# A change to a kernel

A Trainium2 kernel in raw Bass. Each change is traced through the code before it is run; then its result is given, and at the end why.

## The inputs

From the reference program:

~~~python
D_MODEL = 1024
BATCH = 1
SEQ = 512
DEPTH = 2
CHUNK = 64
N_META = 16
D_FF = 2816
N_BRANCH = 3
BRANCH_W = 512
RW_HEADS = 8
RW_HEAD = 64
RW_LORA_W = 64
RW_LORA_A = 64
RW_LORA_G = 128
RW_COLS = 3 * BRANCH_W + RW_LORA_W + RW_LORA_A + RW_LORA_G
RW_GN_EPS = 64e-5
ML_HEADS = 4
ML_HEAD = 128
ML_CONV = 4
ML_CHUNK = 64
ML_COLS = 4 * BRANCH_W + 2 * ML_HEADS
DSA_HEADS = 8
DSA_HEAD = 64
DSA_LATENT = 128
IDX_HEADS = 8
IDX_HEAD = 64
TOPK_MAX = 256
QBLOCK = 128
DSA_COLS = BRANCH_W + DSA_LATENT + IDX_HEADS * IDX_HEAD + IDX_HEAD + IDX_HEADS
GATE_COLS = N_BRANCH * D_MODEL
N_IN = RW_COLS + ML_COLS + DSA_COLS + GATE_COLS
NORM_EPS = 1e-6
kernel_name = "hybrid_rwkv7_mlstm_dsa_macaron_encoder"
_drawn_inputs = setup_inputs
def setup_inputs(seed: int = 0) -> dict:
    key = jax.random.key(seed)
    ks = iter(jax.random.split(key, 32))
    f32 = jnp.float32
    def nrm(shape, scale):
        return jax.random.normal(next(ks), shape, f32) * scale
    return {
        "x": nrm((BATCH, SEQ, D_MODEL), 1.0),
        "meta_tokens": nrm((N_META, D_MODEL), 1.0),
        "norm_gain": 1.0 + nrm((DEPTH, 6, D_MODEL), 0.02),
        "ffn_w_in": nrm((DEPTH, 2, D_MODEL, 2 * D_FF), D_MODEL ** -0.5),
        "ffn_w_out": nrm((DEPTH, 2, D_FF, D_MODEL), D_FF ** -0.5),
        "w_in": nrm((DEPTH, D_MODEL, N_IN), D_MODEL ** -0.5),
        "rw_mu": jax.random.uniform(next(ks), (DEPTH, RW_COLS), f32),
        "rw_w0": jnp.linspace(-6.5, -1.5, BRANCH_W, dtype=f32) + nrm((DEPTH, BRANCH_W), 0.1),
        "rw_w_up": nrm((DEPTH, RW_LORA_W, BRANCH_W), RW_LORA_W ** -0.5),
        "rw_a0": nrm((DEPTH, BRANCH_W), 0.1),
        "rw_a_up": nrm((DEPTH, RW_LORA_A, BRANCH_W), RW_LORA_A ** -0.5),
        "rw_g_up": nrm((DEPTH, RW_LORA_G, BRANCH_W), RW_LORA_G ** -0.5),
        "rw_k_k": 0.85 + nrm((DEPTH, BRANCH_W), 0.02),
        "rw_k_a": 1.0 + nrm((DEPTH, BRANCH_W), 0.02),
        "rw_r_k": nrm((DEPTH, RW_HEADS, RW_HEAD), 0.1),
        "rw_gn_gain": 1.0 + nrm((DEPTH, BRANCH_W), 0.02),
        "rw_gn_bias": nrm((DEPTH, BRANCH_W), 0.02),
        "ml_conv_w": nrm((DEPTH, ML_CONV, 2 * BRANCH_W), ML_CONV ** -0.5),
        "ml_conv_b": nrm((DEPTH, 2 * BRANCH_W), 0.02),
        "ml_i_bias": nrm((DEPTH, ML_HEADS), 0.1),
        "ml_f_bias": jnp.linspace(3.0, 6.0, ML_HEADS, dtype=f32) + nrm((DEPTH, ML_HEADS), 0.1),
        "ml_norm_gain": 1.0 + nrm((DEPTH, BRANCH_W), 0.02),
        "dsa_kv_norm": 1.0 + nrm((DEPTH, DSA_LATENT), 0.02),
        "dsa_w_uk": nrm((DEPTH, DSA_HEADS, DSA_HEAD, DSA_LATENT), DSA_HEAD ** -0.5),
        "dsa_w_uv": nrm((DEPTH, DSA_HEADS, DSA_LATENT, DSA_HEAD), DSA_LATENT ** -0.5),
        "w_branch": nrm((DEPTH, N_BRANCH, BRANCH_W, D_MODEL), BRANCH_W ** -0.5),
        "w_out": nrm((DEPTH, D_MODEL, D_MODEL), D_MODEL ** -0.5),
    }
def setup_inputs(seed=0):
    import zlib
    import numpy as np
    out = dict(_drawn_inputs(seed))
    spreads = {}
    factors = {'rw_k_k': 3.073,
     'rw_gn_gain': 2.938,
     'ml_conv_b': 2.812,
     'ml_i_bias': 64.0,
     'ml_norm_gain': 2.836,
     'dsa_kv_norm': 3.766}
    for name, (base, spread) in spreads.items():
        noise = np.random.default_rng([zlib.crc32(name.encode()), seed]).standard_normal(out[name].shape)
        drawn = base * np.exp(spread * noise) if base else spread * noise
        out[name] = __import__('jax').numpy.asarray(drawn.astype(out[name].dtype))
    for name, factor in factors.items():
        out[name] = (out[name] * factor).astype(out[name].dtype)
    return out
~~~

## The kernel

This version passes the check below. Parts that the changes do not touch are left out, as marked.

~~~python
import math
from contextlib import ExitStack
import numpy as np
import concourse.bass as bass
from concourse import mybir
F32 = mybir.dt.float32
F32R = mybir.dt.float32r
ALU = mybir.AluOpType
ACT = mybir.ActivationFunctionType
AX = mybir.AxisListType.X
ds = bass.ds
P = 128
D_MODEL, SEQ, N_META, DEPTH, D_FF = 1024, 512, 16, 2, 2816
T = SEQ + N_META
H2 = T // 2
KD = D_MODEL // P
# ... lines 17 to 32 left out
G_NORM, G_CONVW, G_CONVB, G_MU, G_W0, G_A0, G_KK, G_KA, G_RK, G_GG, G_GB, G_MLN, G_KVN = (
    0, 48, 80, 88, 102, 106, 110, 114, 118, 122, 126, 130, 134)
G_END = 135
# ... lines 36 to 42 left out
ST_ = [(s, min(P, T - s)) for s in range(0, T, P)]
class Cut:
    def __init__(self, t0):
        self.t0 = t0
# ... lines 47 to 51 left out
WHOLE, TOKENS = Cut(0), Cut(N_META)
# ... lines 53 to 66 left out
def build_program(nc, x, meta_tokens, norm_gain, ffn_w_in, ffn_w_out, w_in, rw_mu, rw_w0, rw_w_up,
# ... lines 68 to 71 left out
    with ctx:
# ... lines 73 to 77 left out
        def S(name):
            if name not in named:
                if len(named) == len(signals):
                    signals.append(sem(f"signal{len(signals)}"))
                named[name] = signals[len(named)]
            return named[name]
        def sb(stack, name, shape, dt=F32, side="left"):
            names[name] = names.get(name, 0) + 1
            return stack.enter_context(nc.sbuf_tensor(f"{name}_{names[name]}", shape, dt, side=side))
        PS = ctx.enter_context(nc.psum_tensor("PS", [P, 8, 512], F32))
# ... lines 88 to 92 left out
        ident = sb(ctx, "ident", [P, P])
# ... lines 94 to 98 left out
        prm = sb(ctx, "prm", [P, G_END])
# ... lines 100 to 153 left out
        class Params:
# ... lines 155 to 183 left out
            def out(self, v, bank):
                v.wait_ge(S("params_turned"), 1)
                nc.vector.tensor_copy(prm[:], bank[:, 0:G_END]).then_inc(S("params"), 1)
        def phase_start(st):
            xt = sb(st, "xt", [P, 5, D_MODEL])
            firstp = Params(st)
            with nc.Block() as block:
# ... lines 191 to 197 left out
                def _(g):
# ... lines 199 to 202 left out
                    g.sem_inc(S("ident"), 1)
# ... lines 204 to 231 left out
                def _(pe):
                    pe.wait_ge(S("ident"), 1)
# ... lines 234 to 259 left out
        class Lead:
            def __init__(self, st, ring, pre, banks, later):
                self.ring, self.pre, self.later = ring, pre, later
                self.rq = sb(st, "rq", [P, 2, 8])
# ... lines 264 to 267 left out
            def gain(self, k):
                return prm[:, self.pre + k:self.pre + k + 1]
            def root(self, act, x):
                act.wait_ge(S("recip"), x + 1)
                nc.scalar.activation(self.rq[:, x], self.rq[:, x], ACT.Sqrt).then_inc(S("rsqrt"), 1)
            def scalar(self, act, between=None):
                nc.scalar.activation(self.rq[:, 0], ones[:, 0:8], ACT.Sqrt).then_inc(S("table"), 1)
# ... lines 275 to 279 left out
                for k in range(KD):
                    act.wait_ge(S("h_new"), k + 1)
                    if self.later:
                        nc.scalar.activation(uh[:, k], h[:, k], ACT.Copy, scale=self.gain(k)).then_inc(S("u_high"), 1)
                    if k >= 2:
                        act.wait_ge(S("h_summed"), k - 1)
                    nc.scalar.activation(self.ring[k % 2], h[:, k], ACT.Square).then_inc(S("squares"), 1)
# ... lines 287 to 291 left out
                else:
                    self.root(act, 1)
                    for k in range(KD):
                        act.wait_ge(S("normed"), k + 1)
                        nc.scalar.activation(uh[:, k], self.ring[k % 4], ACT.Copy).then_inc(S("u_high"), 1)
# ... lines 297 to 305 left out
            def occupy(self, pe, count):
                for _ in range(count):
                    nc.tensor.matmul(self.idle, ones[:], ones[:], start=True, stop=True)
# ... lines 309 to 313 left out
            def tensor_square(self, pe, k):
                pe.wait_ge(S("squares"), k + 1)
                if not self.later:
                    token_square_sums(self.bank, self.ring[k % 2], k == 0, k == KD - 1).then_inc(S("h_summed"), 1)
# ... lines 318 to 323 left out
            def factor(self, v, own, x):
                full = len(ST_) - 1
                m = ST_[full][1]
                rq = self.rq[:, x]
# ... lines 328 to 331 left out
                nc.vector.reciprocal(rq, rq).then_inc(S("recip"), 1)
            def vector(self, v):
# ... lines 334 to 354 left out
                if self.later:
                    own(nc.vector.tensor_scalar(halves(rs[:]), self.wide_sums, 1.0 / D_MODEL, EPS, ALU.mult, ALU.add))
                    v.sem_inc(S("sums_read"), 1)
# ... lines 358 to 361 left out
                def subtract(k):
                    v.wait_ge(S("u_high"), k + 1)
                    nc.vector.tensor_tensor(ul[:, k], self.ring[k % 4], uh[:, k].bitcast(F32), ALU.subtract
                                            ).then_inc(S("u_low"), 1)
                for k in range(KD):
                    if k >= 4:
                        v.wait_ge(S("u_low"), k - 3)
                    nc.vector.scalar_tensor_tensor(out=self.ring[k % 4], in0=h[:, k], scalar=self.gain(k),
# ... lines 370 to 386 left out
        class Out:
            def __init__(self, st, gain, scale, done, cut):
                self.gs = sb(st, "gs", [P, KD])
                self.gain, self.scale, self.done, self.cut = gain, scale, done, cut
            def gains(self, v):
                nc.vector.tensor_scalar(self.gs[:], prm[:, self.gain:self.gain + KD], self.scale, None, ALU.mult
# ... lines 393 to 414 left out
        def phase_ffn(hh, hl, l, which, pre, gain, cut):
            with ExitStack() as st:
# ... lines 417 to 427 left out
                out = Out(st, gain, 0.5, S("unit_done"), cut)
                lead = Lead(st, [hid[:, 0], hid[:, 1]], pre, (6, 4, 0), True)
                nextp = Params(st) if which and l + 1 < DEPTH else None
                with nc.Block() as block:
                    @block.sync
                    def _(sp):
# ... lines 434 to 438 left out
                        for n, (t, k0) in enumerate(first):
# ... lines 440 to 463 left out
                    def _(pe):
# ... lines 465 to 496 left out
                        pe.wait_ge(S("sums_read"), 1)
# ... lines 498 to 521 left out
                        if not nextp:
                            lead.occupy(pe, 5)
# ... lines 524 to 586 left out
                            v.wait_ge(S("gs"), 1)
                            nextp.out(v, PS[:, 0])
            clear()
# ... lines 590 to 596 stand in the diff
            yl = sb(st, "y_low", [P, 4, T], F32R)
            part = sb(st, "part", [P, 2, T])
            high_of = (y0[0], yh, y0[0])
            low_of = (y0[1], yl, y0[1])
            wv = w_in[ds(l, 1)].rearrange("a (k p) n -> p (a k) n", p=P)
# ... lines 602 to 607 stand in the diff
                    if made(s, m) >= 0:
                        units += [("g", s, m, 0), ("g", s, m, 4)]
                    units += [("b", s, m, 0)]
            units += [("o", 0, m, k0) for m in range(KD) for k0 in (0, 4)]
            NU = len(units)
            at_unit = {u: i for i, u in enumerate(units)}
# ... lines 614 to 617 left out
            out = Out(st, gain, 1.0, done, cut)
            with nc.Block() as block:
                @block.sync
                def _(sp):
                    for u, (kind, s, m, k0) in enumerate(units):
# ... lines 623 to 637 left out
                def _(act):
# ... lines 639 to 642 left out
                    def y_high(s, k):
                        if s == 2:
                            act.wait_ge(done, at_unit["b", 0, KD - 1, 0] + 1)
                        nc.scalar.activation(high_of[s][:, k, cut.t0:T], y_of[s][:, k, cut.t0:T], ACT.Copy
                                             ).then_inc(S("y_high"), 1)
                    def gate(s, m):
# ... lines 649 to 651 left out
                        nc.scalar.activation(cut.of(vg[:, n % 4]), gate_ps(n), ACT.Sigmoid).then_inc(act_evac, 1)
                    for u in range(NU + R):
                        if R <= u < NU:
                            high(u)
                        if u < KD:
                            nc.scalar.activation(gates[:, u, cut.t0:T], gates[:, u, cut.t0:T], ACT.Sigmoid).then_inc(S("first_gate"), 1)
                        elif u < KD + EARLY:
                            x = vg[:, u - KD, cut.t0:T]
                            nc.scalar.activation(x, x, ACT.Sigmoid).then_inc(S("first_gate"), 1)
                        if u < R:
                            continue
                        kind, s, m, k0 = units[u - R]
# ... lines 664 to 674 stand in the diff
                        n, q = made(s, m), s * KD + m
                        if kind == "g":
                            if k0 == 0 and n >= 2:
# ... lines 678 to 683 left out
                        else:
# ... lines 685 to 691 left out
                            dst, x, high_, low_, nk = PS[:, 2 * (m % 4):2 * (m % 4) + cut.a, 0:cut.n], k0, mh, ml, KD
# ... lines 693 to 706 left out
                def _(v):
                    own = Chain(v, dve_own)
                    tt = nc.vector.tensor_tensor
                    def y_low(s, k):
# ... lines 711 to 716 stand in the diff
                        v.wait_ge(S("first_gate"), m + 1)
                        tt(cut.of(gates[:, m]), branch_ps(m), cut.of(gates[:, m]), ALU.mult).then_inc(S("multiplied"), 1)
                        if 1 <= m < 5:
                            y_low(1, m - 1)
                    for s in (1, 2):
                        for m in range(KD):
                            n, q = made(s, m), s * KD + m
                            x = gates[:, m, cut.t0:T]
# ... lines 725 to 729 left out
                            factor = vg[:, m % 4]
                            tt(cut.of(part[:, q % 2]), branch_ps(q), cut.of(factor), ALU.mult
                               ).then_inc(S("multiplied"), 1)
                            v.wait_ge(S("multiplied"), q + 1)
                            own(tt(x, x, part[:, q % 2, cut.t0:T], ALU.add))
                            if s == 1 and 1 <= m < 5:
                                y_low(2, m - 1)
                            if s == 2:
                                own(nc.vector.tensor_copy(mh[:, m, cut.t0:T], x))
                                tt(ml[:, m, cut.t0:T], x, mh[:, m, cut.t0:T].bitcast(F32), ALU.subtract).then_inc(S("mixture"), 1)
                    out.add(v)
        def phase_end(st):
            ot = sb(st, "ot", [P, 4, D_MODEL])
            with nc.Block() as block:
                @block.tensor
                def _(pe):
                    for j in range(4):
                        for q in range(2):
# ... lines 748 to 750 left out
                            for f in range(4):
                                last = nc.tensor.transpose(PS[:, n % 4, f * P:(f + 1) * P],
                                                           h[:, 4 * q + f, N_META + j * P:N_META + (j + 1) * P],
                                                           ident[:])
# ... lines 755 to 767 left out
        def phase_rwkv(pj, pj_dsa, tok, y_of, l, st):
            s1, s2, s3, s4 = (sb(st, f"rw_s{i}", [P, 4, T]) for i in range(4))
            gup = sb(st, "gup", [P, BW])
            rq = sb(st, "rw_rq", [P, 8 * len(ST_)])
# ... lines 772 to 775 left out
            wide = sb(early, "wide", [P, 4, len(ST_), P])
            def widen(wide, name):
                for m in range(4):
                    nc.vector.tensor_copy(
                        wide[:, m].rearrange("p j (b n) -> p j b n", b=2),
                        rq[:].rearrange("p (j c) -> p j c", c=8)[:, :, 2 * m:2 * m + 2].unsqueeze(3)
                        .broadcast_to([P, len(ST_), 2, 64])).then_inc(S(name), 1)
            per_parity = half_ones[:].rearrange("p (a b) -> p a b", b=64)[:, :, 0]
            r_, k_, v_ = pj[:, T_R:T_R + 4], pj[:, T_K:T_K + 4], pj[:, T_V:T_V + 4]
            yb, a_, kh = y_of
            fl = lambda t: t.rearrange("p a n -> p (a n)")
            col = lambda c, m: prm[:, c + m:c + m + 1]
# ... lines 788 to 796 left out
            lead = Lead(early, [s4[:, 0], s4[:, 1]], G_NORM + 2 * KD, (0, 2, 6), True)
# ... lines 798 to 806 left out
            with nc.Block() as block:
# ... lines 808 to 824 left out
                def _(v):
                    own = Chain(v, dve_own)
                    nc.vector.tensor_scalar(omm[:], prm[:, G_MU:G_MU + 14], -1.0, 1.0, ALU.mult, ALU.add
                                            ).then_inc(S("omm"), 1)
                    own(nc.vector.tensor_scalar(omka[:], prm[:, G_KA:G_KA + 4], -1.0, 1.0, ALU.mult, ALU.add))
                    lead.vector(v)
                    own(nc.vector.memset(rq[:], 1.0))
# ... lines 832 to 844 left out
                    def mix(i):
# ... lines 846 to 848 left out
                        own(nc.vector.scalar_tensor_tensor(
                            out=pj[:, t, 1:T], in0=raw[:, i % RAW, 0:T - 1], scalar=col(G_MU, t), in1=pj[:, t, 1:T],
# ... lines 851 to 866 left out
                    own(token_sums_out(rq, 2, 1e-24, 0.0, ALU.max, ALU.add))
                    nc.vector.reciprocal(rq[:], rq[:]).then_inc(S("kappa_recip"), 1)
# ... lines 869 to 890 left out
                    ends = full(s2)[:, :, :, CH - 1:CH].broadcast_to([P, 4, NFULL, CH])
                    last_end = s2[:, :, T - 1:T].broadcast_to([P, 4, T - NFULL * CH])
# ... lines 893 to 903 left out
                def _(act):
                    def sigmoid(i):
# ... lines 906 to 908 left out
                        nc.scalar.activation(halves(dst), slot(i), ACT.Sigmoid, bias=col(c, m)
# ... lines 910 to 912 left out
                    def copied(i):
                        t = ORDER[i]
                        act.wait_ge(S("d_out"), i + 1)
                        nc.scalar.activation(pj[:, t], raw[:, i % RAW], ACT.Copy, scale=omm[:, t:t + 1]
                                             ).then_inc(S("copied"), 1)
                    def after(given):
                        if given % KD == 0 and given <= KD * nrw:
                            copied(given // KD - 1)
                        dense.after(act, given, False)
                    def first_high(act, k):
                        if k in (None, 0, 1):
                            dense.after(act, 0, False, {None: 2, 0: 3, 1: 4}[k])
                        if k in (5, 6, 7):
                            dense.after(act, 4 * (k - 4), False)
# ... lines 927 to 929 left out
                    after(16)
                    act.wait_ge(S("mixed"), 1)
                    nc.scalar.activation(th[64:P], pj[64:P, T_WA], ACT.Copy)
                    nc.scalar.activation(th[0:64], pj[0:64, T_WA], ACT.Tanh).then_inc(S("th"), 1)
                    for given in range(20, 44, 4):
                        after(given)
                    after(44)
                    sigmoid(0)
                    sigmoid(1)
                    after(48)
                    sigmoid(2)
                    sigmoid(3)
                    after(52)
                    sigmoid(4)
                    sigmoid(5)
                    after(56)
                    sigmoid(6)
                    sigmoid(7)
                    after(60)
                    act.wait_ge(S("mixed"), 6)
                    nc.scalar.activation(pj[:, T_G], pj[:, T_G], ACT.Sigmoid)
                    after(64)
                    act.wait_ge(S("kappa"), 4)
                    nc.scalar.activation(s4[:], kh, ACT.Square).then_inc(S("kappa_squares"), 1)
                    after(68)
                    after(72)
# ... lines 956 to 964 left out
                    nc.scalar.activation(rq[:], rq[:], ACT.Sqrt).then_inc(S("kappa_rsqrt"), 1)
# ... lines 966 to 970 left out
                def _(pe):
# ... lines 972 to 992 left out
                    pe.wait_ge(S("sums_read"), 1)
# ... lines 994 to 1038 left out
            with nc.Block() as block:
# ... lines 1040 to 1045 left out
                def _(v):
                    tt = nc.vector.tensor_tensor
                    nc.vector.memset(state[:, 0], 0.0).then_inc(S("state"), 1)
                    for g in range(NG + 1):
                        p = g - 1
                        if g < NG:
# ... lines 1052 to 1055 left out
                            tt(below[:], near_ps[:, :, 1],
                               masks[:, 2].unsqueeze(1).broadcast_to([P, 4, 64]), ALU.mult).then_inc(S("below"), 1)
                            v.wait_ge(S("near"), g + 1)
                            tt(za[:], near[:, :, 0], eye2[:].unsqueeze(1).broadcast_to([P, 4, 64]), ALU.add).then_inc(S("first_factor"), 1)
# ... lines 1060 to 1074 left out
                        if g and LEN[p] == CH:
                            v.wait_ge(S("doubled"), g)
                            v.wait_ge(S("x0"), g)
                            tt(x1[:], xps, x0[:], ALU.add).then_inc(S("x1"), 1)
                        if g < NG:
                            v.wait_ge(S("fourth_made"), 2 * g + 2)
                            v.wait_ge(S("first_factor"), g + 1)
                            tt(zb[:], zps, za[:], ALU.add).then_inc(S("second_factor"), 1)
                        if g and LEN[p] == CH:
                            v.wait_ge(S("solved"), g)
                            v.wait_ge(S("x1"), g)
                            tt(x2[:], xps, x1[:], ALU.add).then_inc(S("x2"), 1)
                        if g < NG:
                            v.wait_ge(S("eighth_made"), g + 1)
                            v.wait_ge(S("second_factor"), g + 1)
                            tt(za[:], zps, zb[:], ALU.add).then_inc(S("third_factor"), 1)
                        if g and g < NG:
                            v.wait_ge(S("state_made"), g)
                            v.wait_ge(S("faded"), g)
                            tt(state[:, g % 2], sps, faded[:], ALU.add).then_inc(S("state"), 1)
                        if g < NG:
                            v.wait_ge(S("inverse_made"), g + 1)
                            v.wait_ge(S("third_factor"), g + 1)
                            tt(inv[:], zps, za[:], ALU.add).then_inc(S("inverse"), 1)
# ... lines 1099 to 1341 left out
            with nc.Block() as block:
# ... lines 1343 to 1346 left out
                def _(v):
# ... lines 1348 to 1365 left out
                    def gated(m):
                        v.wait_ge(S("joined"), m + 1)
                        v.wait_ge(S("gates"), m + 1)
# ... lines 1369 to 1380 left out
                    nc.vector.reciprocal(rq[:], rq[:]).then_inc(S("var_recip"), 1)
# ... lines 1382 to 1393 left out
                def _(act):
# ... lines 1395 to 1398 left out
                    nc.scalar.activation(rq[:], rq[:], ACT.Sqrt).then_inc(S("var_rsqrt"), 1)
                @block.tensor
                def _(pe):
# ... lines 1402 to 1424 left out
                    def gates(m):
# ... lines 1426 to 1448 left out
        class Dense:
# ... lines 1450 to 1546 left out
            def after(self, act, given, whole=True, upto=None):
# ... lines 1548 to 1556 left out
        def phase_dsa(pj, tok, of_ml, y_of, l, st):
# ... lines 1558 to 1593 left out
            with nc.Block() as block:
# ... lines 1595 to 1604 left out
                def _(pe):
                    def index(j, hd):
# ... lines 1607 to 1612 left out
                        for k0, k1 in spans(t0 + n):
                            last = nc.tensor.matmul(flat(2 * q)[0:n, k0:k1], pj[QI + hd // 2][b:b + 64, t0:t0 + n],
                                                    pj[KI][b:b + 64, k0:k1], start=True, stop=True)
                        last.then_inc(S("index"), 1)
                    def logits(j, hd):
# ... lines 1618 to 1623 left out
                        for k0, k1 in spans(t0 + n):
                            last = nc.tensor.matmul(flat(2 * q)[0:n, k0:k1], qlat[:, hd, t0:t0 + n],
                                                    pj[CKV][:, k0:k1], start=True, stop=True)
                        last.then_inc(S("logits"), 1)
                    def turn(j, hd):
# ... lines 1629 to 1633 left out
                        for m in list(range(1, j + 1)) + [0]:
# ... lines 1635 to 1638 left out
                            last = nc.tensor.transpose(dst, lg[0:n, e % 3, k0:k0 + kn], ident[0:n, 0:n])
# ... lines 1640 to 1660 left out
                    for hd in range(H):
# ... lines 1662 to 1664 left out
                        for a in range(2):
                            last = nc.tensor.matmul(PS[:, 2 * m + a, 0:H2], wuk[b:b + 64, hd // 2],
                                                    pj[Q0 + hd // 2][b:b + 64, a * H2:(a + 1) * H2],
# ... lines 1668 to 1672 left out
                    for j, (t0, n) in enumerate(QT):
                        nc.tensor.matmul(PS[0:n, j], pj[CKV][:, t0:t0 + n], wuv[:].rearrange("p a d -> p (a d)"),
# ... lines 1675 to 1679 left out
                    for j, (t0, n) in enumerate(QT):
# ... lines 1681 to 1700 left out
                def _(act):
# ... lines 1702 to 1735 left out
                    def values_out(j, a):
                        t0, n = QT[j]
                        act.wait_ge(S("value_made"), j * H // 2 + a + 1)
                        nc.scalar.activation(y_of[2][:, a, t0:t0 + n], PS[:, 5, 0:n], ACT.Copy).then_inc(S("y"), 1)
# ... lines 1740 to 1742 left out
                    for hd in range(H):
# ... lines 1744 to 1747 left out
                        if hd == 3:
                            dense.after(act, 0)
                    dense.after(act, START[0])
                    for j, (t0, n) in enumerate(QT):
                        if j + 1 < NQ:
                            if j == 0:
                                relus(0, 0)
                                relus(0, 1)
                                dense.after(act, START[0] + START[1])
# ... lines 1757 to 1760 left out
                            else:
                                dense.after(act, sum(START))
# ... lines 1763 to 1767 left out
                        for hd in range(H):
# ... lines 1769 to 1775 left out
                            dense.after(act, given_after[j * H + hd])
# ... lines 1777 to 1780 left out
                def _(v):
# ... lines 1782 to 1805 left out
                    nc.vector.scalar_tensor_tensor(out=ckv, in0=ckv, scalar=prm[:, G_KVN:G_KVN + 1], in1=rs[:],
                                                   op0=ALU.mult, op1=ALU.mult).then_inc(S("ckv"), 1)
                    dense.lows(v, dense.RING)
                    for j, (t0, n) in enumerate(QT):
                        own(nc.vector.tensor_scalar(wi[0:n, j], tok[0:n, j, 0:H], 512.0 ** -0.5, None, ALU.mult))
                    own(nc.vector.memset(bias[:, 0, 0:N_META], 0.0))
                    for j, (t0, n) in enumerate(QT):
# ... lines 1813 to 1815 left out
                    for j, (t0, n) in enumerate(QT):
# ... lines 1817 to 1851 left out
                        if more:
                            nk1 = sum(QT[j + 1])
                            b1 = bias[:, (j + 1) % 2]
# ... lines 1855 to 1861 stand in the diff
            cv0 = sb(st, "cv0", [P, T])
            vt = sb(st, "vt", [P, NS, BW])
            weights = sb(st, "weights", [P, T])
# ... lines 1865 to 1868 left out
            one4 = ones[0:4, 0:1].broadcast_to([4, T])
# ... lines 1870 to 1872 left out
            ss = sb(st, "ss", [P, 2, T])
            tmp4, bsum, msum = nmb[0:4, H - 1], ss[0:4, 1], ss[0:4, 0]
            den, floor = (sb(st, n, [P, 4 * len(ST_)]) for n in ("den", "floor"))
# ... lines 1876 to 1882 stand in the diff
                cut.of(gates[:, EARLY + t] if t < KD - EARLY else vg[:, t - (KD - EARLY)]), ps, ACT.Copy)
            dense = Dense(st, w_in[ds(l, 1)].rearrange("a (k p) n -> p (a k) n", p=P),
                          [((0, C_GATE + P * (EARLY + t), P),) for t in range(KD)], put, (6, 2, 6, 2, 6, 6, 6, 6), ring=ring, ahead=branch_blocks(l)[0:4], cut=cut)
# ... lines 1886 to 1893 left out
            OUT_FIRST, OUT_REST = PS[:, 3, 0:P], (PS[:, 4], PS[:, 5])
            SCORE_BANK = (0, 2, 0, 1, 2)
            sums = lambda hd: OUT_REST[hd % 2][:, 0:4 * NS]
# ... lines 1897 to 1903 stand in the diff
            def score_out(i, j0, j1):
                return (flat(0)[:, SHIFT + j0:SHIFT + j1] if i == 0 else
                        PS[:, SCORE_BANK[i], j0 - P:j1 - P])
            def value_out(hd, j0, j1):
                return OUT_FIRST[:, j0:j1] if j1 <= P else OUT_REST[hd % 2][:, j0 - P + 112:j1 - P + 112]
            with nc.Block() as block:
                @block.sync
                def _(sp):
                    for c, src in enumerate((ml_i_bias, ml_f_bias)):
# ... lines 1913 to 1916 left out
                def _(pe):
                    def scores(e):
                        hd, i = steps[e]
                        s0, n = ST_[i]
# ... lines 1921 to 1928 left out
                    def values(e):
                        hd, i = steps[e]
                        s0, n = ST_[i]
# ... lines 1932 to 1934 left out
                        if i == 0 and hd >= 2:
                            pe.wait_ge(S("sums_read"), hd - 1)
# ... lines 1937 to 1941 left out
                    def column_sums(dst, src, hd, name):
                        for j, (t0, n) in enumerate(ST_):
# ... lines 1944 to 1952 left out
                    def occupy(count):
                        for _ in range(count):
                            nc.tensor.matmul(PS[:, 6, 0:P], ones[:], ones[:], start=True, stop=True,
                                             skip_group_check=True)
                    def spread_factor(hd):
                        pe.wait_ge(S("factor"), hd + 1)
                        for j, (t0, n) in enumerate(ST_):
                            last = nc.tensor.matmul(flat(H_SPREAD[hd])[:, t0:t0 + n],
                                                    rq[0:n, 4 * j + hd:4 * j + hd + 1].broadcast_to([n, P]),
                                                    ident[0:n, 0:n], start=True, stop=True)
                        last.then_inc(S("h_spread"), 1)
                    for g in range(2):
                        for j, (t0, n) in enumerate(QT):
                            b, c = (1, 0) if j == 4 else (0, t0)
                            last = nc.tensor.transpose(PS[0:4, 2 * g + b, c:c + n], tok[0:n, j, 8 + 4 * g:12 + 4 * g],
                                                       ident[0:n, 0:n])
                    last.then_inc(S("gates_turned"), 1)
                    for j, (t0, n) in enumerate(ST_):
                        if j >= 4:
                            pe.wait_ge(S("v_out"), j - 3)
                        for m in range(4):
                            last = nc.tensor.transpose(PS[0:n, 4 + j % 4, m * P:(m + 1) * P],
                                                       vg[:, m, t0:t0 + n], ident[:])
                        last.then_inc(S("v_turned"), 1)
                    pe.wait_ge(S("v_out"), 4)
                    occupy(10)
# ... lines 1979 to 1982 left out
                    for j, (t0, n) in enumerate(ST_):
                        last = nc.tensor.transpose(PS[0:n, 0, 4 * j:4 * j + 4], tmp4[:, t0:t0 + n], ident[0:4, 0:4])
# ... lines 1985 to 2004 left out
                    for j, (t0, n) in enumerate(ST_):
                        last = nc.tensor.transpose(PS[0:n, 3, 4 * j:4 * j + 4], bsum[:, t0:t0 + n], ident[0:4, 0:4])
# ... lines 2007 to 2009 left out
                    for e, (hd, i) in enumerate(steps):
# ... lines 2011 to 2020 left out
                    spread_factor(0)
                    dense.blocks(pe, TAIL // 2)
                    square_sums(H - 1)
                    spread_factor(1)
# ... lines 2025 to 2033 stand in the diff
                    own(g.memset(triangle[:], 0.0))
                    g.affine_select(out=triangle[:], in_=triangle[:], compare_op=ALU.is_ge, fill=NEG, base=0,
                                    pattern=[[1, P]], channel_multiplier=-1).then_inc(S("triangle"), 1)
                    for u in range(dense.units):
                        dense.low(g, u)
                    for u in range(dense.units, dense.all_units - 1):
# ... lines 2040 to 2045 stand in the diff
                @block.vector
                def _(v):
                    own = Chain(v, dve_own)
                    tt = nc.vector.tensor_tensor
                    def convolve(m):
                        w, dst = tile(m), convolved(m)
                        own(nc.vector.tensor_scalar(
                            dst, pj[:, m], prm[:, G_CONVW + 24 + w:G_CONVW + 25 + w],
                            prm[:, G_CONVB + w:G_CONVB + w + 1], ALU.mult, ALU.add))
                        for back in (1, 2, 3):
                            c = G_CONVW + 8 * (3 - back) + w
                            own(nc.vector.scalar_tensor_tensor(
                                out=dst[:, back:T], in0=pj[:, m, 0:T - back], scalar=prm[:, c:c + 1],
# ... lines 2059 to 2083 left out
                    for j, (t0, n) in enumerate(ST_):
# ... lines 2085 to 2087 left out
                    for t in (den, floor, rq):
# ... lines 2089 to 2091 left out
                    def decay(e):
                        hd, i = steps[e]
                        s0, n = ST_[i]
# ... lines 2095 to 2110 left out
                    def read_sums(hd):
# ... lines 2112 to 2114 left out
                        both(rq, hsums(hd), hd)
                        v.sem_inc(S("sums_read"), 1)
                    def normalizer(first, last):
                        d, f, r = (t[:].rearrange("p (j h) -> p j h", h=H)[:, :, first:last] for t in (den, floor, rq))
                        own(tt(f, f, d, ALU.max))
                        own(nc.vector.tensor_scalar(d, d, -1.0, None, ALU.mult))
                        own(tt(d, f, d, ALU.max))
                        own(nc.vector.reciprocal(d, d))
                        own(nc.vector.tensor_scalar(r, r, 1.0 / P, None, ALU.mult))
                        own(tt(r, r, d, ALU.mult))
                        own(tt(r, r, d, ALU.mult))
                        own(nc.vector.tensor_scalar(r, r, EPS, None, ALU.add))
                        own(nc.vector.reciprocal(r, r))
                        v.sem_inc(S("h_recip"), 1)
                    def factor(hd):
                        r = rq[:, hd::4]
                        tt(r, r, den[:, hd::4], ALU.mult).then_inc(S("factor"), 1)
                    def normalized(hd):
# ... lines 2133 to 2139 stand in the diff
                    v.wait_ge(S("triangle"), 1)
                    decay(0)
                    decay(1)
# ... lines 2143 to 2146 left out
                    for e, (hd, i) in enumerate(steps):
                        if e + 2 < len(steps):
                            decay(e + 2)
                        s0, n = ST_[i]
# ... lines 2151 to 2157 left out
                        if i:
# ... lines 2159 to 2161 left out
                            tt(total, total, ss[0:n, e % 2, s0:T], ALU.add
# ... lines 2163 to 2170 left out
                    normalized(0)
                    read_sums(H - 1)
                    normalizer(H - 1, H)
# ... lines 2174 to 2181 stand in the diff
                    def v_out(j):
                        n = ST_[j][1]
                        act.wait_ge(S("v_turned"), j + 1)
# ... lines 2185 to 2190 left out
                    dense.after(act, 0, upto=1)
                    act.wait_ge(S("gates_in"), 1)
                    own(nc.scalar.activation(msum[:], gf[:], ACT.Abs))
                    own(nc.scalar.activation(msum[:], msum[:], ACT.Exp, scale=-1.0))
                    own(nc.scalar.activation(msum[:], msum[:], ACT.Ln, bias=1.0))
                    act.sem_inc(S("softplus"), 1)
                    dense.after(act, 0)
                    dense.after(act, 4)
                    nc.scalar.activation(pj[:, MO:MO + 4], pj[:, MO:MO + 4], ACT.Sigmoid).then_inc(S("o_gate"), 1)
                    dense.after(act, 8)
                    dense.after(act, 12)
                    act.wait_ge(S("floor_log"), 1)
                    nc.scalar.activation(bsum, bsum, ACT.Exp).then_inc(S("floor_exp"), 1)
                    dense.after(act, 16)
# ... lines 2205 to 2207 left out
                    for m in range(8):
                        if m < 6:
                            dense.after(act, 20 + 4 * m)
                        silu(m)
                    def first_out(hd):
                        act.wait_ge(S("summed"), NS * hd + 1)
                        nc.scalar.activation(hy[:, hd, 0:P], OUT_FIRST, ACT.Copy).then_inc(S("first_out"), 1)
                    def sums_out(hd):
                        act.wait_ge(S("summed"), NS * (hd + 1))
                        nc.scalar.activation(hy[:, hd, P:T], value_out(hd, P, T), ACT.Copy).then_inc(S("sums_out"), 1)
                        act.wait_ge(S("first_out"), hd + 1)
                        act.wait_ge(S("sums_out"), hd + 1)
                        nc.scalar.activation(hq(hd), hy[:, hd], ACT.Square).then_inc(S("h_squares"), 1)
                    def root(first, last, count):
                        act.wait_ge(S("h_recip"), count)
                        r = rq[:].rearrange("p (j h) -> p j h", h=H)[:, :, first:last]
                        nc.scalar.activation(r, r, ACT.Sqrt).then_inc(S("h_rsqrt"), 1)
                    for e, (hd, i) in enumerate(steps):
                        s0, n = ST_[i]
# ... lines 2227 to 2239 left out
                        if e:
                            dense.after(act, given[e - 1], upto=dense.units)
# ... lines 2242 to 2244 left out
                    dense.after(act, given[-1])
                    for k in range(4):
                        nc.scalar.activation(y0[0][:, k, cut.t0:T], y_of[0][:, k, cut.t0:T], ACT.Copy
                                             ).then_inc(S("y_high"), 1)
                    dense.after(act, KD * dense.tiles)
# ... lines 2250 to 2255 left out
        for l in range(DEPTH):
            after = WHOLE if l + 1 < DEPTH else TOKENS
            def ffn(which, gain, cut):
                with ExitStack() as st:
                    hh = sb(st, "hidden_high", [P, KF, T], F32R)
                    hl = sb(st, "hidden_low", [P, KF, T], F32R)
                    phase_ffn(hh, hl, l, which, G_NORM + KD * 4 * which, gain, cut)
            ffn(0, G_NORM + KD, WHOLE)
            with ExitStack() as outer:
                y_dsa = sb(outer, "y_dsa", [P, 4, T])
                y_of = (fo[:, 0:4], fo[:, 4:8], y_dsa[:])
                tok = sb(outer, "tok", [P, 5, 16], side="right")
                gates = sb(outer, "gates", [P, KD, T])
                with ExitStack() as late:
                    with ExitStack() as front:
                        kv = sb(front, "kv_dsa", [P, 2, T])
                        pj_dsa = ([gates[:, t] for t in range(4)] + [kv[:, 0]] + [gates[:, 4 + t] for t in range(4)] +
                                  [kv[:, 1]])
                        with ExitStack() as st:
                            pj = sb(st, "pj_rw", [P, 14, T])
                            phase_rwkv(pj, pj_dsa, tok, y_of, l, st)
                            clear()
                        vg = sb(outer, "vg", [P, EARLY, T], side="right")
                        pj_ml = sb(late, "pj_ml", [P, 12, T], side="right")
                        of_ml = ([pj_ml[:, 2 * t] for t in range(4)] + [pj_ml[:, 2 * t + 1] for t in range(4)] +
                                 [vg[:, t] for t in range(4)] +
                                 [pj_ml[:, 8 + t] for t in range(4)])
                        with ExitStack() as st:
                            phase_dsa(pj_dsa, tok, of_ml, y_of, l, st)
                        clear()
# ... lines 2286 to 2301 stand in the diff
        run(phase_end)
_INS = ["x", "meta_tokens", "norm_gain", "ffn_w_in", "ffn_w_out", "w_in", "rw_mu", "rw_w0", "rw_w_up", "rw_a0",
        "rw_a_up", "rw_g_up", "rw_k_k", "rw_k_a", "rw_r_k", "rw_gn_gain", "rw_gn_bias", "ml_conv_w", "ml_conv_b",
# ... lines 2305 to 2318 left out
~~~

## The check

Each version is built for the chip and then run in the instruction-level simulator with its race detector on. The run must end, and the outputs must be finite and agree with the reference within bounds. A version can fail by a data race, a semaphore race, a deadlock, NaN or inf, wrong values, a read of memory that it has not written, or a refusal by the build. The simulator fills memory that was never written with NaN and refuses most reads of bytes that still belong to an earlier tile. The race detector takes semaphore waits and drains, with what follows from them, as order. Queue order serves between TensorE's matmuls and transposes, except in the row-tile case below; on another engine it does not order a compute instruction's write after an earlier compute instruction's read, whatever the distance. It also counts as data races, when nothing orders them, two engines on one PSUM bank and 32-partition quadrant, reads included; two matmuls from different row tiles of one tiling mode into one bank and quadrant; and two Pool instructions in which different Q7 cores both read or both write the same 16 partitions, the cores being counted from each operand's start partition. A wait on an engine's compute instruction covers its earlier compute instructions. Most reads of SBUF or PSUM bytes last written under another tensor's name are refused, padding included.

## Change 1, to the kernel above

~~~diff
--- before.py
+++ after.py
@@ -590,7 +590,7 @@
         def branch_blocks(l):
             wb = w_branch[ds(l, 1)].rearrange("a g (k p) n -> p (a g k) n", p=P)
             return [wb[:, 0:4, m * P:(m + 1) * P] for m in range(KD)]
-        def phase_merge(gates, vg, y0, y_of, mh, ml, ring, l, gain, cut, st):
+        def phase_merge(gates, vg, y0, y_of, mh, ml, rq, o_gate, ring, l, gain, cut, st):
             R = 4
             W, WH, WL = ring
             yh = sb(st, "y_high", [P, 4, T], F32R)
@@ -602,6 +602,8 @@
             wo = w_out[ds(l, 1)].rearrange("a (k p) n -> p (a k) n", p=P)
             wb = w_branch[ds(l, 1)].rearrange("a g (k p) n -> p (a g k) n", p=P)
             made = lambda s, m: (s - 1) * KD + m - EARLY
+            hy = y_of[1]
+            factor_of = lambda hd: PS[:, 2 * (hd - 2):2 * (hd - 2) + 2].rearrange("p a n -> p (a n)")[:, 0:T]
             units = [("b", 0, m, 0) for m in range(KD)]
             for s in (1, 2):
                 for m in range(KD):
@@ -664,11 +666,17 @@
                         if kind == "g" and k0:
                             gate(s, m)
                         if kind == "b" and s < 2 and m < 4:
+                            if s == 0 and m >= 2:
+                                act.wait_ge(S("last_heads"), m - 1)
                             y_high(s + 1, m)
                         if kind == "o" and k0:
                             out.put(act, m, u - R + 1)
                 @block.tensor
                 def _(pe):
+                    for j, (t0, n) in enumerate(ST_):
+                        last = nc.tensor.matmul(factor_of(3)[:, t0:t0 + n], rq[0:n, 4 * j + 3:4 * j + 4].broadcast_to([n, P]),
+                                                ident[0:n, 0:n], start=True, stop=True)
+                    last.then_inc(S("last_spread"), 1)
                     for u, (kind, s, m, k0) in enumerate(units):
                         if u >= R:
                             pe.wait_ge(S("split"), u - R + 1)
@@ -711,6 +719,13 @@
                         v.wait_ge(S("y_high"), 4 * (s - 1) + k + 1)
                         tt(low_of[s][:, k, cut.t0:T], y_of[s][:, k, cut.t0:T], high_of[s][:, k, cut.t0:T].bitcast(F32),
                            ALU.subtract).then_inc(S("y_low"), 1)
+                    for hd in (2, 3):
+                        if hd == 3:
+                            v.wait_ge(S("last_spread"), 1)
+                        own(tt(hy[:, hd], hy[:, hd], factor_of(hd), ALU.mult))
+                        nc.vector.scalar_tensor_tensor(
+                            out=hy[:, hd], in0=hy[:, hd], scalar=prm[:, G_MLN + hd:G_MLN + hd + 1], in1=o_gate[:, hd - 2],
+                            op0=ALU.mult, op1=ALU.mult).then_inc(S("last_heads"), 1)
                     out.gains(v)
                     for m in range(KD):
                         v.wait_ge(done, at_unit["b", 0, m, 0] + 1)
@@ -1855,7 +1870,7 @@
                             own(nc.vector.tensor_scalar(b1[:, 0:nk1], score[:, 0:nk1], TAKEN, NEG,
                                                         ALU.not_equal, ALU.mult))
                             own(nc.vector.memset(b1[0:64, nk1 - 64:nk1], NEG))
-        def phase_mlstm(pj, vg, tok, gates, y_of, y0, ring, l, cut, st):
+        def phase_mlstm(pj, vg, tok, gates, y_of, y0, rq, ring, l, cut, st):
             H = 4
             MO = 8
             NS = len(ST_)
@@ -1876,7 +1891,6 @@
             tile = lambda m: m // 2 + 4 * (m % 2)
             convolved = lambda m: pj[:, m - 1] if m else cv0[:]
             hq = lambda hd: convolved(2 * hd)
-            rq = sb(st, "ml_rq", [P, 4 * len(ST_)])
             flat = lambda b: PS[:, b:b + 2].rearrange("p a n -> p (a n)")
             hy = y_of[1]
             put = lambda act, t, ps: nc.scalar.activation(
@@ -1897,7 +1911,7 @@
             hsums = lambda hd: OUT_REST[hd % 2][:, 32:32 + 4 * NS]
             pair = lambda b: PS[:, b:b + 2, 0:H2]
             SPREAD = (4, 0, 4, 0)
-            H_SPREAD = (0, 2, 0, 4)
+            H_SPREAD = (0, 2, 0)
             rest = ST_[-1][1]
             def spans(j0):
                 return ((0, P), (P, T)) if j0 == 0 else ((j0, T),)
@@ -2025,9 +2039,7 @@
                     pe.wait_ge(S("h_normed"), 1)
                     spread_factor(2)
                     pe.wait_ge(S("d_out"), dense.tiles)
-                    occupy(6)
-                    pe.wait_ge(S("sums_read"), H)
-                    spread_factor(3)
+                    occupy(8)
                 @block.gpsimd
                 def _(g):
                     own = Chain(g, pool_own)
@@ -2040,6 +2052,8 @@
                         dense.low(g, u)
                     for k in range(4):
                         g.wait_ge(S("y_high"), k + 1)
+                        if k == 1:
+                            g.wait_ge(S("h_recip"), 2)
                         g.tensor_tensor(y0[1][:, k, cut.t0:T], y_of[0][:, k, cut.t0:T],
                                         y0[0][:, k, cut.t0:T].bitcast(F32), ALU.subtract)
                     dense.low(g, dense.all_units - 1)
@@ -2133,7 +2147,8 @@
                         v.wait_ge(S("h_spread"), hd + 1)
                         own(tt(hy[:, hd], hy[:, hd], flat(H_SPREAD[hd])[:, 0:T], ALU.mult))
                         v.sem_inc(S("h_normed"), 1)
-                        v.wait_ge(S("o_gate"), 1)
+                        if hd == 0:
+                            v.wait_ge(S("o_gate"), 1)
                         nc.vector.scalar_tensor_tensor(
                             out=hy[:, hd], in0=hy[:, hd], scalar=prm[:, G_MLN + hd:G_MLN + hd + 1], in1=pj[:, MO + hd],
                             op0=ALU.mult, op1=ALU.mult)
@@ -2174,8 +2189,6 @@
                     normalized(1)
                     v.wait_ge(S("h_rsqrt"), 2)
                     factor(H - 1)
-                    normalized(2)
-                    normalized(3)
                 @block.scalar
                 def _(act):
                     own = Chain(act, act_own)
@@ -2286,16 +2299,18 @@
                     ring = tuple(sb(outer, n, [P, 4, 4, P], dt)
                                  for n, dt in (("W", F32), ("W_high", F32R), ("W_low", F32R)))
                     y0 = tuple(sb(outer, n, [P, 4, T], F32R) for n in ("y0_high", "y0_low"))
+                    ml_rq = sb(outer, "ml_rq", [P, 4 * len(ST_)])
                     with ExitStack() as st:
-                        phase_mlstm(pj_ml, vg, tok, gates, y_of, y0, ring, l, after, st)
+                        phase_mlstm(pj_ml, vg, tok, gates, y_of, y0, ml_rq, ring, l, after, st)
                     clear()
+                o_gate = sb(outer, "o_gate", [P, 2, T], side="right")
                 if debug is not None:
                     debug(nc, "fo", fo, l)
                     debug(nc, "y_dsa", y_dsa, l)
                 mh = sb(outer, "mixed_high", [P, KD, T], F32R)
                 ml = sb(outer, "mixed_low", [P, KD, T], F32R)
                 with ExitStack() as st:
-                    phase_merge(gates, vg, y0, y_of, mh, ml, ring, l, G_NORM + 3 * KD, after, st)
+                    phase_merge(gates, vg, y0, y_of, mh, ml, ml_rq, o_gate, ring, l, G_NORM + 3 * KD, after, st)
                 clear()
             ffn(1, G_NORM + 5 * KD, after)
         run(phase_post_norm)
~~~

### Trace

1. The hunks in order.
- `phase_merge` takes `rq` and `o_gate`.
- In `phase_merge`, `hy = y_of[1]`, and `factor_of(hd)` gives PSUM banks 0,1 for hd 2 and banks 2,3 for hd 3.
- Act in merge: in s = 0 with m = 2, 3 it waits `last_heads` at 1 and 2 before `y_high(1, m)`.
- PE in merge: five matmuls from `rq` columns 4j+3 and `ident` go into banks 2,3, then `last_spread` rises to 1.
- Vector in merge: heads 2 and 3 of `hy` are multiplied by the factor, then by `G_MLN` gain and `o_gate[:, hd - 2]`. `last_heads` is incremented twice.
- `phase_mlstm` takes `rq`. The local `ml_rq` goes, and `H_SPREAD` loses its fourth entry.
- PE in mlstm: `occupy(8)` replaces `occupy(6)`, the wait for `sums_read` at H, and `spread_factor(3)`.
- Pool in mlstm: a wait for `h_recip` at 2 is added at k = 1.
- Vector in mlstm: the `o_gate` wait is made only at hd 0, and `normalized(2)` and `normalized(3)` are removed.
- Outer code: `ml_rq` is made on `outer`, left side. After `late` closes, `o_gate` [P, 2, T] is made on `outer`, right side. Both are passed on.

2. Removed PE work. Does anything still wait for `h_spread` at 4 or `h_normed` at 3 or 4? `normalized(hd)` waits `h_spread` at hd+1 and now runs for 0 and 1 only. PE still calls `spread_factor(2)` after `h_normed` reaches 1, which `normalized(0)` supplies. `spread_factor` indexes `H_SPREAD[hd]` for 0, 1, 2 only, so the three entries (0, 2, 0) suffice. No printed wait is stranded.

3. Pool wait. Can `h_recip` >= 2 deadlock? `normalizer` increments it once per call. `normalizer(H - 1, H)` is printed at the end, after `normalized(0)` and `read_sums(H - 1)`, and an earlier call must exist because `root` takes a count. The second increment needs `normalized(0)`, so it needs `h_spread` 1 from PE. Before `spread_factor(0)` PE runs `dense` blocks, whose lows up to `dense.units`, and on to `all_units - 2`, are issued before this loop on Pool. Only `dense.low(g, all_units - 1)` follows the loop. That unit belongs to the blocks taken ahead for the merge. No cycle shows in the printed lines.

4. `rq` across phases. Is head 3's column final before the merge reads it? Vector ends with `factor(H - 1)`, which writes `rq[:, 3::4]`. The block ends and `clear()` follows, so the merge PE reads a finished value. The tensor `ml_rq` is one allocation on `outer` under one name for both phases, so that read keeps its name. For j = 0 the operands are `rq[0:128, 3:4]` broadcast to [128, 128] and `ident[0:128, 0:128]`. For j = 4, n = 16, the column is 19 of 20 and the output is columns 512 to 527. Bank 2 holds flat columns 0 to 511 and bank 3 starts at 512, so no matmul crosses a bank. All rows start at partition 0. These operands are legal.

5. Factor of head 2. `spread_factor(2)` wrote `flat(0)`, which is banks 0,1, and `factor_of(2)` is `PS[:, 0:2]`. The later `occupy` writes bank 6, so the factor survives. PSUM is one tensor `PS`, so the name holds too. `normalized(2)` used to consume it in mlstm. Now the merge vector does so across a block boundary, which also orders it.

6. Can the merge PE overwrite banks 0,1 before vector has read them? Units 0 to 3 start without a `split` wait. The banks of `branch_ps` and any further waits sit in left-out lines. The "o" units use `2 * (m % 4)`, but they come late. The printed lines leave the branch banks open, so no verdict rests on them.

7. Act and vector order on `hy`. `y_high(1, 2)` waits `last_heads` 1 and `y_high(1, 3)` waits 2. Vector increments at the end of each head's second operation, so act reads complete heads. Vector waits for nothing from act before that, so no cycle arises. The y_high calls for m = 0, 1 read heads 0 and 1, finished in mlstm. In `scalar_tensor_tensor` both tensor inputs are in SBUF from partition 0, and `tt` has one PSUM input, so the operands are legal.

8. `o_gate`: who writes its bytes? `o_gate = sb(outer, "o_gate", [P, 2, T], side="right")` makes a fresh tensor. The right stack before it was `tok`, `vg`, `pj_ml`, and `pj_ml` went with `late`. If the right side grows downward, `pj_ml` covers 12 × 528 × 4 = 25344 bytes just below `vg`, and the new tensor covers the top 4224 of them. Those are rows 10 and 11 of `pj_ml`. With `MO = 8` they are exactly `pj[:, MO + 2]` and `pj[:, MO + 3]`, which the mlstm act engine put through Sigmoid. So numerically the alias delivers the gates of heads 2 and 3.

9. The name question then decides. The last write of those bytes is `nc.scalar.activation(pj[:, MO:MO + 4], ..., ACT.Sigmoid)`, into the tensor `pj_ml`. Does any line write `o_gate` afterwards? The outer code goes straight from its creation to the debug call, `mh`, `ml` and `phase_merge`. In the merge the changed lines only read it, as `in1=o_gate[:, hd - 2]`, and the unchanged merge code cannot know a parameter that did not exist before. The check refuses most reads of bytes last written under another tensor's name. The first such read is the vector instruction for hd = 2, layer 0, and it is reached on every schedule.

10. Could the build refuse first for space? `o_gate` adds 4224 bytes in the merge, where `pj_ml` (25344) is gone but `mh`, `ml`, `yh`, `yl` and `part` are present. The total cannot be formed, since the permanent buffers are left out. The addition is small, and nothing printed shows it overflowing. The `hy` slices and the [P, 1] gain keep legal forms.

11. Could a race be met earlier? The instructions before the read are head 2's `tt` on banks 0,1 and PE's matmuls on banks 2,3, which are different banks. Only the unseen branch banks remain, and that fault is merely possible. The `o_gate` read is certain.

12. Weighing. The semaphore plumbing, moved `rq` and spread matmuls hold as far as printed. The certain fault is `o_gate`, a fresh tensor laid over freed `pj_ml` rows, read by the merge vector before any write under its own name. The forecast is a refused read of another tile's bytes, in layer 0's merge.

Verdict before the run: it reads memory that it has not written, or goes out of bounds (chance of passing: 6 in 100).

### Result

The version read memory that it had not written, or went out of bounds.

~~~text
RuntimeError: Attempt to read data for sbuf tensor o_gate_1 (id: 104) accessed memory that's potentially conflicting with
  - pj_ml_1 (line 86, 
~~~

## Trying a fix

Steps 8 and 9 found this: the message's `o_gate_1` is the fresh tensor, and `pj_ml_1` is the name under which its bytes were written; the text is cut after that. The repair must give the gates of heads 2 and 3 one lasting tensor, written under its own name.

~~~diff
--- before.py
+++ after.py
@@ -1871,5 +1871,5 @@
                                                         ALU.not_equal, ALU.mult))
                             own(nc.vector.memset(b1[0:64, nk1 - 64:nk1], NEG))
-        def phase_mlstm(pj, vg, tok, gates, y_of, y0, rq, ring, l, cut, st):
+        def phase_mlstm(pj, vg, tok, gates, y_of, y0, rq, o_gate, ring, l, cut, st):
             H = 4
             MO = 8
@@ -2210,5 +2210,6 @@
                     dense.after(act, 0)
                     dense.after(act, 4)
-                    nc.scalar.activation(pj[:, MO:MO + 4], pj[:, MO:MO + 4], ACT.Sigmoid).then_inc(S("o_gate"), 1)
+                    nc.scalar.activation(pj[:, MO:MO + 2], pj[:, MO:MO + 2], ACT.Sigmoid)
+                    nc.scalar.activation(o_gate[:], o_gate[:], ACT.Sigmoid).then_inc(S("o_gate"), 1)
                     dense.after(act, 8)
                     dense.after(act, 12)
@@ -2290,8 +2291,9 @@
                             clear()
                         vg = sb(outer, "vg", [P, EARLY, T], side="right")
-                        pj_ml = sb(late, "pj_ml", [P, 12, T], side="right")
+                        o_gate = sb(outer, "o_gate", [P, 2, T], side="right")
+                        pj_ml = sb(late, "pj_ml", [P, 10, T], side="right")
                         of_ml = ([pj_ml[:, 2 * t] for t in range(4)] + [pj_ml[:, 2 * t + 1] for t in range(4)] +
                                  [vg[:, t] for t in range(4)] +
-                                 [pj_ml[:, 8 + t] for t in range(4)])
+                                 [pj_ml[:, 8 + t] for t in range(2)] + [o_gate[:, t] for t in range(2)])
                         with ExitStack() as st:
                             phase_dsa(pj_dsa, tok, of_ml, y_of, l, st)
@@ -2302,7 +2304,6 @@
                     ml_rq = sb(outer, "ml_rq", [P, 4 * len(ST_)])
                     with ExitStack() as st:
-                        phase_mlstm(pj_ml, vg, tok, gates, y_of, y0, ml_rq, ring, l, after, st)
+                        phase_mlstm(pj_ml, vg, tok, gates, y_of, y0, ml_rq, o_gate, ring, l, after, st)
                     clear()
-                o_gate = sb(outer, "o_gate", [P, 2, T], side="right")
                 if debug is not None:
                     debug(nc, "fo", fo, l)
~~~

`of_ml` now hands the last two gate tiles to `o_gate`, Sigmoid runs there under that name, and the merge reads the same tensor. Ten rows plus two keep the space total, and `pj_ml` still leaves the right stack first. The increment on the second Sigmoid covers the first. The risks are a left-out use of rows 10 or 11, and the unseen branch banks against banks 0 to 3; both look smaller than the cure. Chance of passing: 83 in 100.

The patched version passed the check.

The pass confirms that the merge reads `o_gate` under the name that wrote it, in the simulator only; the patched version was not run on a chip. The patch removes the refused read and keeps the move of heads 2 and 3. If the right side grows downward, `o_gate` and the ten rows of `pj_ml` lie on the same bytes as before and hold the same values, so in that case the patch only quiets the check. It gives up one Sigmoid over four rows for two over two. The forecast's doubts about left-out uses of rows 10 and 11 and about the branch banks did not come true. No hunk was tested alone.

## Why change 1 failed

The deciding rule is the stated check: most reads of bytes last written under another tensor's name are refused, and the merge vector's read of `o_gate` is one of them. Before the change, `normalized(2)` and `normalized(3)` read `pj[:, MO + hd]` inside `phase_mlstm`, while `late` was open, so writer and reader shared one name.

On a chip (not run) names do not exist. If the right side grows downward, `o_gate` covers rows 10 and 11 of the old `pj_ml`, `MO + 2` and `MO + 3`, already put through Sigmoid, so the values would likely be right and only the checker objects. The allocator's direction is not printed, so neither the code nor a skill page settles this.

The trace in hindsight. The trace's forecast was right, and steps 8 and 9 decided it. The recounts hold: 12 × 528 × 4 = 25344 and 2 × 528 × 4 = 4224, column 4 × 4 + 3 = 19, flat column 512 opening bank 3.

Step 8 rests on a guess, stated as an if, about the side's growth. Step 3 infers an earlier `normalizer` call, and step 6 leaves the branch banks open because their lines are left out. The patched version keeps the same merge code and the Pool wait for `h_recip`, so its pass settles the doubts of steps 3 and 6 for the simulator, and step 10's space doubt too; it does not show which way the right side grows. No second fault showed.

To carry over. When a change keeps data past the life of its buffer by allocating a new tensor over the freed bytes, look for a write under the new name before the first read. Matching addresses and finished values do not satisfy this check.
